# A change to a kernel

A Trainium2 kernel in raw Bass. Each change is traced through the code before it is run; then its result is given, and at the end why.

## The inputs

From the reference program:

~~~python
D_MODEL = 2048
BATCH = 1
SEQ = 512
DEPTH = 1
GLA_HEADS = 4
GLA_DK = 128
GLA_DV = 256
GLA_RANK = 16
GLA_GATE_NORM = 16.0
GLA_CHUNK = 64
SWA_HEADS = 16
SWA_KV_HEADS = 2
SWA_HEAD_DIM = 64
WINDOW = 128
ROPE_THETA = 10000.0
D_FF = 5632
CONV_WIDTH = 3
EPS = 1e-6
NEG_INF = -1e30
GLA_QK_W = GLA_HEADS * GLA_DK
GLA_V_W = GLA_HEADS * GLA_DV
SWA_Q_W = SWA_HEADS * SWA_HEAD_DIM
SWA_KV_W = SWA_KV_HEADS * SWA_HEAD_DIM
MIX_WIDTH = GLA_V_W + SWA_Q_W
IN_SPLITS = (GLA_QK_W, GLA_QK_W, GLA_V_W, GLA_V_W, GLA_RANK, SWA_Q_W, SWA_KV_W, SWA_KV_W)
IN_WIDTH = GLA_QK_W * 2 + GLA_V_W * 2 + GLA_RANK + SWA_Q_W + SWA_KV_W * 2
kernel_name = "hymba_gla_swa_sink_convffn"
_drawn_inputs = setup_inputs
def setup_inputs(seed: int = 0) -> dict:
    key = jax.random.key(seed)
    ks = jax.random.split(key, 18)
    f32 = jnp.float32
    def nrm(k, shape, scale):
        return jax.random.normal(k, shape, dtype=f32) * scale
    x = jax.random.normal(ks[0], (BATCH, SEQ, D_MODEL), dtype=f32)
    offset = jax.random.randint(ks[1], (BATCH, 1), 0, 1024, dtype=jnp.int32)
    positions = offset + jnp.arange(SEQ, dtype=jnp.int32)[None, :]
    return {
        "x": x,
        "positions": positions,
        "attn_norm": 1.0 + nrm(ks[2], (DEPTH, D_MODEL), 0.02),
        "w_in": nrm(ks[3], (DEPTH, D_MODEL, IN_WIDTH), D_MODEL ** -0.5),
        "w_a_up": nrm(ks[4], (DEPTH, GLA_RANK, GLA_QK_W), GLA_RANK ** -0.5),
        "b_a_up": nrm(ks[5], (DEPTH, GLA_QK_W), 0.1),
        "gla_norm": 1.0 + nrm(ks[6], (DEPTH, GLA_DV), 0.02),
        "sinks": nrm(ks[7], (DEPTH, SWA_HEADS), 0.5),
        "w_out": nrm(ks[8], (DEPTH, MIX_WIDTH, D_MODEL), MIX_WIDTH ** -0.5),
        "ffn_norm": 1.0 + nrm(ks[9], (DEPTH, D_MODEL), 0.02),
        "w_gate": nrm(ks[10], (DEPTH, D_MODEL, D_FF), D_MODEL ** -0.5),
        "w_up": nrm(ks[11], (DEPTH, D_MODEL, D_FF), D_MODEL ** -0.5),
        "conv_w": nrm(ks[12], (DEPTH, CONV_WIDTH, D_FF), CONV_WIDTH ** -0.5),
        "conv_b": nrm(ks[13], (DEPTH, D_FF), 0.01),
        "w_down": nrm(ks[14], (DEPTH, D_FF, D_MODEL), D_FF ** -0.5),
        "final_norm": 1.0 + nrm(ks[15], (D_MODEL,), 0.02),
    }
def setup_inputs(seed=0):
    import zlib
    import numpy as np
    out = dict(_drawn_inputs(seed))
    spreads = {}
    factors = {'attn_norm': 3.042,
     'b_a_up': 2.957,
     'gla_norm': 6.344,
     'sinks': 64.0,
     'ffn_norm': 3.981,
     'conv_b': 30.061,
     'final_norm': 7.564}
    for name, (base, spread) in spreads.items():
        noise = np.random.default_rng([zlib.crc32(name.encode()), seed]).standard_normal(out[name].shape)
        drawn = base * np.exp(spread * noise) if base else spread * noise
        out[name] = __import__('jax').numpy.asarray(drawn.astype(out[name].dtype))
    for name, factor in factors.items():
        out[name] = (out[name] * factor).astype(out[name].dtype)
    return out
~~~

## The kernel

This version passes the check below. Parts that the changes do not touch are left out, as marked.

~~~python
from contextlib import ExitStack
import numpy as np
import concourse.bass as bass
from concourse import mybir
F32 = mybir.dt.float32
F32R = mybir.dt.float32r
I32 = mybir.dt.int32
U32 = mybir.dt.uint32
ALU = mybir.AluOpType
ACT = mybir.ActivationFunctionType
AX = mybir.AxisListType
P = 128
SEQ, DM = 512, 2048
TT = SEQ // P
KT = DM // P
NW = 512
QC = 4
GH, DK, DV, RANK, CH = 4, 128, 256, 16, 64
NCH = SEQ // CH
SH, KVH, HD, WIN = 16, 2, 64, 128
THETA, EPS, NEG = 10000.0, 1e-6, -1e30
DFF = 5632
FB = DFF // NW
FT = DFF // P
C_GQ, C_GK, C_GV, C_GG = 0, 512, 1024, 2048
C_GA = 3072
C_SQ = C_GA + RANK
C_SK = C_SQ + SH * HD
SMALL = RANK + 2 * KVH * HD
Q_KQ = 4
Q_REST = Q_KQ + 8
Q_OUT = 36
Q_FFN = Q_OUT + 16
Q_LOOP = Q_FFN + 8
Q_LAST = Q_LOOP + 12 * (FB - 1)
Q_END = Q_LAST + 4
LAST = ((0, 2), (1, 2), (0, 3), (1, 3), (2, 2), (2, 3), (3, 2), (3, 3))
S_PREP = 64
S_GLA = 72
S_KROPE = 84
S_QROPE = (97, 113)
S_SWA = 106
UNITS = KVH * TT * 4
R_ATTN, R_FFN, R_GN, R_BA, R_ALL = 0, 16, 32, 34, 38
TWO_PI = 6.283185307179586
# ... lines 46 to 48 left out
MAGIC = 12582912.0
PI_IN = 3.1415925
Y_ACT = 768
def unit_of(u):
    return u // 16, (u % 16) // 4, 4 * (u // 16) + u % 4
def loaded(q):
    return 16 * (q // 2 + 1) + 32 * min(q // 2 + 1, 2)
def build(nc, x, positions, attn_norm, w_in, w_a_up, b_a_up, gla_norm, sinks, w_out, ffn_norm,
# ... lines 57 to 59 left out
    def place(name, shape, dt=F32, at=None):
        size = 4 * int(np.prod(shape[1:]))
        off = top[0] if at is None else at
        if at is None:
            top[0] += (size + 31) // 32 * 32
        return nc.alloc_sbuf_tensor_at(name, shape, dt, offset=off), off
    raw, _ = place("raw", [P, 2, QC * NW])
    whi, _ = place("whi", [P, 2, QC * NW], F32R)
    wlo, _ = place("wlo", [P, 2, QC * NW], F32R)
    ahi, _ = place("actT_hi", [P, KT, SEQ], F32R)
    alo, _ = place("actT_lo", [P, KT, SEQ], F32R)
# ... lines 71 to 111 left out
    S, _ = place("S", [P, 2, DV])
    sT, _ = place("sT", [P, 2, P])
    on, _ = place("on", [P, 2, DV])
# ... lines 115 to 130 left out
    psA = ctx.enter_context(nc.psum_tensor("psA", [P, 4, 512], F32))
    psB = ctx.enter_context(nc.psum_tensor("psB", [P, 4, 512], F32))
    ps = (psA, psB)
    def sem(name):
        return ctx.enter_context(nc.semaphore(name))
    raw_loaded = [sem(f"raw_loaded{i}") for i in range(2)]
    hi_done, lo_done = sem("hi_done"), sem("lo_done")
    quad_used = sem("quad_used")
    x_loaded = [sem(f"x_loaded{n}") for n in range(4)]
# ... lines 140 to 178 left out
    def pf_after(G):
        return 3 + 4 * G
    def quad(t, slot, width=NW):
        return t[:, slot, 0:QC * width].rearrange("p (c n) -> p c n", c=QC)
    def proj_full(eng, G, f):
        if f < 3:
            before = 0 if isinstance(G, int) and G == 0 else 3 * G - 1
            eng.wait_ge(proj_done, before + f + 1)
        else:
            eng.wait_ge(quad_used, 4 * G + 4)
    def bank_full(eng, g, f, q_last):
        if f < 3:
            eng.wait_ge(bank_done, 3 * g + f + 1)
        else:
            eng.wait_ge(quad_used, q_last + 1)
    block = ctx.enter_context(nc.Block())
    @block.sync
    def _(sp):
        def load(q, src, slot, first=False):
            sp.lower_ap_dma(src)
            if not first:
                sp.wait_ge(lo_done, q - 1)
            sp.dma_start(quad(raw, slot), src).then_inc(raw_loaded[slot], 16)
        def load_narrow(q):
            if q >= 2:
                sp.wait_ge(lo_done, q - 1)
            dst = quad(raw, q % 2, SMALL)
            rows = w_in_r[:, QC * q:QC * q + QC, :]
            for to, col, n in ((0, C_SK, P), (P, C_GA, RANK), (P + RANK, C_SK + P, P)):
                sp.dma_start(dst[:, :, to:to + n], rows[:, :, col:col + n]).then_inc(raw_loaded[q % 2], 16)
# ... lines 209 to 226 left out
        for n, (col, _) in enumerate(groups):
            for j in range(4):
                load(Q_REST + 4 * n + j, w_in_r[:, QC * j:QC * j + QC, col:col + NW], j % 2)
        with sp.Fori(0, 4) as n:
            for j in range(4):
                kt = (8 + QC * j) % KT
                load(Q_OUT + 4 * n + j, w_out_r[:, kt:kt + QC, bass.ts(n, NW)], j % 2)
        for m, w in enumerate((w_gate_r, w_up_r)):
            for j in range(4):
# ... lines 236 to 252 left out
    def _(pool):
        steps = [0]
        def step(ins):
            steps[0] += 1
            ins.then_inc(pool_step, 1)
            pool.wait_ge(pool_step, steps[0])
# ... lines 259 to 279 left out
        def inverse_root(n, val, res):
            pool.wait_ge(ms_ready, n + 1)
            pool.tensor_tensor(res, val, mhalf[:, 0:1], ALU.pow).then_inc(rstd_ready, 1)
        for t in range(TT):
            inverse_root(t, ms[:, t:t + 1], rstd[:, t:t + 1])
        def swa_q_lo(u):
            _, n, tile = unit_of(u)
            pool.wait_ge(q_hi, u + 1)
            for e in range(2):
                rows, other = slice(HD * e, HD * e + HD), slice(HD * (1 - e), HD * (1 - e) + HD)
                ins = pool.tensor_tensor(qs[other, u % 3, e, :], sq[rows, tile, P * n:P * n + P],
                                        qs[rows, u % 3, e, :].bitcast(F32), ALU.subtract)
            ins.then_inc(q_lo, 1)
        for n in range(GH * TT):
# ... lines 294 to 303 left out
        def scale_silu(b):
            for j in range(4):
                pool.wait_ge(silu_done, 4 * b + j + 1)
                pool.tensor_tensor(sg[:, j, :], sg[:, j, :], rB[:, :], ALU.mult).then_inc(silu_scaled, 1)
# ... lines 308 to 311 left out
        pool.wait_ge(gain_loaded, 16)
        def gain(t, n, count):
            pool.wait_ge(sq_sum, count)
            col = slice(NW * n, NW * n + NW)
            pool.tensor_tensor(hres[:, t, col], hres[:, t, col], fgain[:, col], ALU.mult).then_inc(hg_ready, 1)
        for n in range(2):
# ... lines 318 to 325 left out
    def _(act):
        def split_hi(q, slot, n=QC * NW, used=True):
            act.wait_ge(raw_loaded[slot], loaded(q) if isinstance(q, int) else 8 * (q - slot) + 80)
            if used:
                act.wait_ge(quad_used, q - 1)
            act.activation(whi[:, slot, 0:n], raw[:, slot, 0:n], ACT.Copy).then_inc(hi_done, 1)
        def square_sum(t, n, count, j):
            if not isinstance(count, int) or count >= 2:
                act.wait_ge(sq_sum, count - 1)
            act.activation(junk[:, j, :], hres[:, t, NW * n:NW * n + NW], ACT.Square,
                           accum_out=ss[:, t, n:n + 1]).then_inc(sq_sum, 1)
        def u_split_hi(r, ft):
            act.wait_ge(u_turned, KT * r + ft + 1)
            act.activation(ahi[:, (ft, (8 + ft) % KT)[r], :], psB[:, ft % 4, :], ACT.Copy,
                           scale=pc[:, (R_ATTN, R_FFN)[r] + ft:(R_ATTN, R_FFN)[r] + ft + 1]).then_inc(u_hi, 1)
# ... lines 341 to 375 left out
        def gla_square(m):
            act.wait_ge(o_done, m + 1)
            if m >= 2:
                act.wait_ge(o_turned, m - 1)
                act.wait_ge(o_ms, m - 1)
            act.activation(on[:, m % 2, :], psB[:, 2, 0:DV], ACT.Square, accum_out=g_ss[:, m % 2:m % 2 + 1]).then_inc(o_sq, 1)
        def gla_norm_out(m):
            act.wait_ge(o_rstd, m + 1)
            act.activation(on[:, m % 2, :], psB[:, 2, 0:DV], ACT.Copy, scale=g_rs[:, m % 2:m % 2 + 1]).then_inc(o_norm, 1)
        def swa_k_hi():
            act.wait_ge(k_ready, 1)
            act.wait_ge(o_done, GH * TT)
            act.activation(kk_hi[:, :, :], kdup[:, :, :], ACT.Copy).then_inc(k_hi, 1)
        def swa_q_hi(u):
            _, n, tile = unit_of(u)
            act.wait_ge(q_ready, tile + 1)
            if u >= 3:
                act.wait_ge(sc_done, u - 2)
            for e in range(2):
                rows = slice(HD * e, HD * e + HD)
                ins = act.activation(qs[rows, u % 3, e, :], sq[rows, tile, P * n:P * n + P], ACT.Copy)
            ins.then_inc(q_hi, 1)
        def swa_exp(u):
            w = unit_of(u)[1] > 0
            c0 = 0 if w else WIN
            act.wait_ge(negm, u + 1)
            for e in range(2):
                act.activation(prob[:, u % 3, e, c0:], prob[:, u % 3, e, c0:], ACT.Exp,
                               bias=s_small[:, u % 3, 1, e:e + 1], scale=HD ** -0.5,
                               accum_out=s_small[:, u % 3, 3, e:e + 1]).then_inc(p_exp, 1)
            act.wait_ge(sinkm, u + 1)
            act.activation(s_small[:, u % 3, 2, :], s_small[:, u % 3, 2, :], ACT.Exp).then_inc(sink_exp, 1)
        def swa_pT(u):
            a = 0 if unit_of(u)[1] else 2
            act.wait_ge(p_turned, u + 1)
            if u >= 2:
                act.wait_ge(pv_done, u - 1)
            act.activation(pT[:, u % 2, a:, :], psB[:, 2, :].rearrange("p (a q) -> p a q", q=P)[:, a:, :], ACT.Copy)\
               .then_inc(pT_ready, 1)
        def swa_out(u):
            _, n, tile = unit_of(u)
            act.wait_ge(pv_done, u + 1)
            act.activation(sq[:, tile, P * n:P * n + P], psB[:, 3, 0:P], ACT.Copy)\
               .then_inc(so_ready, 1)
        def extras(s):
            m = s - S_GLA
            if 0 <= m < 8 * GH and m % 2 == 1:
                gla_square(m // 2)
                gla_norm_out(m // 2)
            for h in range(GH):
                if 0 <= s - (S_PREP + 8 * h) < 8:
                    gla_prep(h, s - (S_PREP + 8 * h))
            if s == S_SWA - 2:
                swa_k_hi()
                swa_q_hi(0)
                swa_q_hi(1)
            if 2 <= s - S_SWA + 2 < UNITS:
                swa_q_hi(s - S_SWA + 2)
            if 0 <= s - S_SWA - 2 < UNITS:
                swa_pT(s - S_SWA - 2)
            if 0 <= s - S_SWA < UNITS:
                swa_exp(s - S_SWA)
            if 0 <= s - S_SWA - 3 < UNITS:
                swa_out(s - S_SWA - 3)
        def gate_silu_part(g):
            for f in range(4 * g, 4 * g + 4):
                act.wait_ge(g_scaled, f + 1)
                act.activation(gsil[:, f % 4, :], gsil[:, f % 4, :], ACT.Silu).then_inc(gate_silu, 1)
# ... lines 444 to 452 left out
        for n, (_, kind) in enumerate(groups):
            for j in range(4):
                q = Q_REST + 4 * n + j
                if Q_REST < q < Q_OUT - 1:
                    split_hi(q + 1, (j + 1) % 2)
                for s in range(4 * q, 4 * q + 4):
                    if s == 4 * Q_REST + 16 * n + 15 and kind == "v":
                        for f in range(4):
                            proj_full(act, 3 + n, f)
                            act.activation(v[:, f, NW * n:NW * n + NW], psA[:, f, :], ACT.Copy, scale=rstd[:, f:f + 1])\
                               .then_inc(proj_free, 1)
                    extras(s)
        split_hi(Q_OUT, 0)
        gate_silu_part(0)
        act.wait_ge(quad_used, Q_OUT)
        act.wait_ge(so_ready, UNITS)
        def mix_tile(m):
            kt = (8 + m) % KT
            if kt >= 8:
                act.activation(ahi[:, kt, :], sq[:, kt - 8, :], ACT.Copy).then_inc(mix_hi, 1)
            else:
                act.wait_ge(gla_mixed, kt + 1)
                act.activation(ahi[:, kt, :].rearrange("p (t c) -> p t c", t=TT), v[:, :, P * kt:P * kt + P], ACT.Copy)\
                   .then_inc(mix_hi, 1)
        for m in range(KT):
            if m == 4:
                gate_silu_part(1)
            mix_tile(m)
            if m % 4 == 3:
                split_hi(Q_OUT + m // 4 + 1, (m // 4 + 1) % 2)
        def h_square(n, t):
            act.wait_ge(bank_free, 4 * n + t + 1)
            act.wait_ge(sq_sum, 16 + 4 * n + t - 1)
            act.activation(junk[:, t % 2, :], hres[:, t, bass.ts(n, NW)], ACT.Square,
                           accum_out=ss[:, t, bass.ds(n, 1)]).then_inc(sq_sum, 1)
        for t in range(TT):
            h_square(0, t)
        with act.Fori(1, 3) as n:
            for j in range(4):
                split_hi(Q_OUT + 1 + 4 * n + j, (j + 1) % 2)
            for t in range(TT):
                h_square(n, t)
        for ft in range(12):
            u_split_hi(1, ft)
            if ft % 3 == 1:
                split_hi(Q_OUT + 13 + ft // 3, (1 + ft // 3) % 2)
        split_hi(Q_FFN + 1, 1)
        for ft in range(12, KT):
            u_split_hi(1, ft)
        for t in range(TT):
            square_sum(t, 3, 28 + t, t % 2)
        for j in range(2, 4):
            split_hi(Q_FFN + j, j % 2)
        def gate_in(b, j, g):
            act.wait_ge(bank_free, 4 * g + j + 1)
            if not isinstance(b, int) or b or j >= 2:
                act.wait_ge(silu_done, 4 * b + j - 1)
            act.activation(conv[:, j % 2, :], gate[:, j % 2, :], ACT.Identity, scale=cw[:, 2, bass.ds(4 * b + j, 1)],
                           bias=cw[:, 3, bass.ds(4 * b + j, 1)]).then_inc(conv_in, 1)
        def gate_silu_out(b, j):
            act.wait_ge(conv_done, 4 * b + j + 1)
            act.activation(sg[:, j, :], conv[:, j % 2, :], ACT.Silu).then_inc(silu_done, 1)
        def gate_evac(b, g, first=False):
            if not first:
                act.wait_ge(h_lo, 4 * b)
            gate_in(b, 0, g)
            for j in range(4):
                if j < 3:
                    gate_in(b, j + 1, g)
                gate_silu_out(b, j)
        def hidden_hi(b, g):
            for j in range(4):
                act.wait_ge(bank_free, 4 * g + j + 1)
                act.activation(hT_hi[:, j, :], sg[:, j, :], ACT.Copy).then_inc(h_hi, 1)
        split_hi(Q_FFN + 4, 0)
        split_hi(Q_FFN + 5, 1)
        gate_evac(0, 4, first=True)
        for j in range(2, 4):
            split_hi(Q_FFN + 4 + j, j % 2)
        split_hi(Q_LOOP, 0)
        with act.Fori(1, FB) as b:
            q0 = Q_LOOP - 12 + 12 * b
            g0 = 6 * b
            split_hi(q0 + 1, 1)
            hidden_hi(b - 1, g0 - 1)
            for j in range(1, 4):
                split_hi(q0 + j + 1, (j + 1) % 2)
            split_hi(q0 + 5, 1)
            gate_evac(b, g0)
            for j in range(5, 12):
                split_hi(q0 + j + 1, (j + 1) % 2)
        hidden_hi(FB - 1, 6 * FB - 1)
        for n in range(4):
            if n < 3:
                split_hi(Q_LAST + n + 1, (n + 1) % 2)
            if 1 <= n < 3:
                for t in range(TT):
                    act.wait_ge(bank_free, 24 * FB + 4 * (n - 1) + t + 1)
                    square_sum(t, n - 1, 32 + 4 * (n - 1) + t, t % 2)
        def y_part(t):
            act.wait_ge(rstd_ready, 2 * TT + t + 1)
            act.wait_ge(hg_ready, 2 * TT + t + 1)
            act.activation(hres[:, t, 0:Y_ACT], hres[:, t, 0:Y_ACT], ACT.Copy, scale=rstd[:, t:t + 1]).then_inc(y_act, 1)
        for k, (t, n) in enumerate(LAST):
            act.wait_ge(bank_free, 24 * FB + 8 + k + 1)
            square_sum(t, n, 40 + k, k % 2)
            if k == 3:
                y_part(0)
            if k >= 3 and n == 3:
                y_part(t)
    @block.vector
    def _(dve):
        setups = [0]
        def step(ins):
            setups[0] += 1
            ins.then_inc(setup_step, 1)
            dve.wait_ge(setup_step, setups[0])
        def split_lo(q, slot, n=QC * NW):
            dve.wait_ge(hi_done, q + 1)
            dve.tensor_tensor(wlo[:, slot, 0:n], raw[:, slot, 0:n], whi[:, slot, 0:n].bitcast(F32), ALU.subtract)\
               .then_inc(lo_done, 1)
        def mean_square(r, t, count, with_diag=True):
            dve.wait_ge(sq_sum, count)
            dve.tensor_reduce(ms[:, t:t + 1], ss[:, t, :], AX.X, ALU.add).then_inc(ms_step, 1)
            dve.wait_ge(ms_step, TT * r + t + 1)
            dve.tensor_scalar(ms[:, t:t + 1], ms[:, t:t + 1], 1.0 / DM, EPS, ALU.mult, ALU.add).then_inc(ms_ready, 1)
        def make_diag(r, t):
            dve.wait_ge(rstd_ready, TT * r + t + 1)
            if r:
                dve.wait_ge(rb_done, r)
            dve.tensor_scalar(diag[:, t, :], ident[:, :], rstd[:, t:t + 1], None, ALU.mult).then_inc(diag_ready, 1)
        def u_split_lo(r, ft):
            g = (R_ATTN, R_FFN)[r] + ft
            dve.wait_ge(u_hi, KT * r + ft + 1)
            to = (ft, (8 + ft) % KT)[r]
            dve.scalar_tensor_tensor(out=alo[:, to, :], in0=psB[:, ft % 4, :], scalar=pc[:, g:g + 1],
                                     in1=ahi[:, to, :].bitcast(F32), op0=ALU.mult, op1=ALU.subtract).then_inc(u_lo, 1)
        def spread_rstd(r):
            dve.wait_ge(rb_done, r + 1)
            dve.tensor_copy(rB[:, :], psB[:, 0, :]).then_inc(rb_ready, 1)
        dve.wait_ge(rows_turned, 3)
        dve.tensor_copy(pc[:, :], psA[:, 0, 0:R_ALL]).then_inc(cols_ready, 1)
        dve.tensor_copy(cw[:, :, :], psA[:, 0, 64:64 + 4 * FT].rearrange("p (a f) -> p a f", a=4)).then_inc(cols_ready, 1)
        dve.wait_ge(cols_ready, 2)
        for ft in range(KT):
            u_split_lo(0, ft)
            if ft == 0:
                split_lo(0, 0, QC * SMALL)
            if ft == 3:
                split_lo(1, 1, QC * SMALL)
            if ft in (8, 12):
                split_lo(ft // 4, ft // 4 % 2, QC * SMALL)
        split_lo(4, 0)
        for t in range(TT):
            mean_square(0, t, 12 + t + 1)
        for t in range(TT):
            make_diag(0, t)
        def gla_prep(h, k):
            kh, qh = kq[:, h, :], kq[:, 4 + h, :]
            if k == 0:
                dve.wait_ge(z_abs, h + 1)
                if h >= 1:
                    dve.wait_ge(e_neg, h)
                dve.tensor_scalar(t2[:, :], psB[:, 0, :], pc[:, R_BA + h:R_BA + h + 1], 0.0, ALU.add, ALU.min).then_inc(z_min, 1)
            if k == 1:
                dve.wait_ge(z_min, h + 1)
                dve.wait_ge(z_ln, h + 1)
                dve.tensor_tensor(t2[:, :], t2[:, :], t1[:, :], ALU.subtract).then_inc(z_la, 1)
                dve.wait_ge(z_la, h + 1)
                dve.tensor_tensor_scan(bc[:, :], keep[:, :], t2[:, :], 0.0, ALU.mult, ALU.add).then_inc(bcum, 1)
            if k == 2:
                dve.wait_ge(bcum, h + 1)
                if h >= 1:
                    dve.wait_ge(kd_turned, h)
                b3 = bc[:, :].rearrange("p (n c) -> p n c", c=CH)
                dve.tensor_tensor(t3[:, :].rearrange("p (n c) -> p n c", c=CH),
                                  b3[:, :, CH - 1:CH].broadcast_to([P, NCH, CH]), b3, ALU.subtract).then_inc(to_last, 1)
            if k == 3:
                dve.wait_ge(e_pos, h + 1)
                dve.scalar_tensor_tensor(out=qh, in0=qh, scalar=DK ** -0.5, in1=t1[:, :], op0=ALU.mult, op1=ALU.mult).then_inc(q_e, 1)
                dve.wait_ge(e_last, h + 1)
                dve.tensor_tensor(t3[:, :], t3[:, :], kh, ALU.mult).then_inc(k_d, 1)
                dve.wait_ge(e_neg, h + 1)
                dve.tensor_tensor(kh, kh, t2[:, :], ALU.mult).then_inc(k_e, 1)
        def gla_scores(m):
            dve.wait_ge(st_done, m + 1)
            if m >= 2:
                dve.wait_ge(gla_mm, m - 1)
            dve.copy_predicated(sT[:, m % 2, :], gla_mask[:, :].bitcast(U32), psB[:, 1, 0:P])\
               .then_inc(st_ready, 1)
        def gla_state(h, n):
            if n == 7:
                return
            kv = psB[:, 3, 0:DV]
            new = S[:, (n + 1) % 2, :]
            dve.wait_ge(kv_done, 7 * h + n + 1)
            if n == 0:
                if h >= 1:
                    dve.wait_ge(o_done, TT * h)
                dve.tensor_copy(new, kv).then_inc(s_ready, 1)
            else:
                dve.wait_ge(e_dec, h + 1)
                dve.wait_ge(s_ready, 7 * h + n)
                dve.scalar_tensor_tensor(out=new, in0=S[:, n % 2, :], scalar=dec[:, h % 2, n:n + 1], in1=kv,
                                         op0=ALU.mult, op1=ALU.add).then_inc(s_ready, 1)
        def gla_ms(m):
            dve.wait_ge(o_sq, m + 1)
            if m >= 2:
                dve.wait_ge(o_rstd, m - 1)
            dve.tensor_scalar(g_ms[:, m % 2:m % 2 + 1], g_ss[:, m % 2:m % 2 + 1], 1.0 / DV, EPS, ALU.mult, ALU.add).then_inc(o_ms, 1)
        def gla_out(m):
            h, c = m // TT, m % TT
            dve.wait_ge(o_turned, m + 1)
            for j in range(2):
                ins = dve.tensor_scalar(v[:, c, DV * h + P * j:DV * h + P * j + P], psB[:, 0, P * j:P * j + P],
                                        pc[:, R_GN + j:R_GN + j + 1], None, ALU.mult)
            ins.then_inc(o_ready, 1)
# ... lines 670 to 683 left out
        def swa_k_lo():
            dve.wait_ge(k_hi, 1)
            dve.tensor_tensor(kk_lo[:, :, :], kdup[:, :, :], kk_hi[:, :, :].bitcast(F32), ALU.subtract).then_inc(k_lo, 1)
        def swa_max(u):
            i, n, tile = unit_of(u)
# ... lines 689 to 697 left out
            dve.wait_ge(mx_done, 2 * u + 2)
            hs = slice(2 * tile, 2 * tile + 2)
            dve.scalar_tensor_tensor(out=k[:, 1, :], in0=k[:, 0, :], scalar=-HD ** -0.5, in1=nsink[:, hs],
                                     op0=ALU.mult, op1=ALU.min).then_inc(negm, 1)
            dve.wait_ge(negm, u + 1)
            dve.tensor_tensor(k[:, 2, :], sink_b[:, hs], k[:, 1, :], ALU.add).then_inc(sinkm, 1)
        def swa_norm(u):
            c0 = 0 if unit_of(u)[1] else WIN
            k = s_small[:, u % 3, :, :]
            dve.wait_ge(p_exp, 2 * u + 2)
            dve.wait_ge(sink_exp, u + 1)
            dve.tensor_tensor(k[:, 3, :], k[:, 3, :], k[:, 2, :], ALU.add).then_inc(den, 1)
            dve.wait_ge(den, u + 1)
            dve.reciprocal(k[:, 4, :], k[:, 3, :]).then_inc(rden, 1)
            dve.wait_ge(rden, u + 1)
            for e in range(2):
                ins = dve.tensor_scalar(prob[:, u % 3, e, c0:], prob[:, u % 3, e, c0:], k[:, 4, e:e + 1], None, ALU.mult)
            ins.then_inc(p_ready, 1)
        def extras(s):
            m = s - S_GLA
            if 0 <= m < 8 * GH:
                gla_state(m // 8, m % 8)
            if -1 <= m < 8 * GH - 1 and m % 2 == 1:
                gla_scores((m + 1) // 2)
            if 0 <= m < 8 * GH and m % 2 == 1:
                gla_ms(m // 2)
            if 0 <= m - 2 < 8 * GH and m % 2 == 1:
                gla_out((m - 2) // 2)
            if 0 <= s - S_SWA < UNITS:
                swa_max(s - S_SWA)
            for h in range(GH):
                if 0 <= s - (S_PREP + 8 * h) < 8:
                    gla_prep(h, s - (S_PREP + 8 * h))
            k = s - S_KROPE
            if k == 0:
                dve.wait_ge(proj_free, 1)
                dve.wait_ge(trig_ready, 2)
                rope(kraw[:, :], 0)
            if k == 1:
                ins = rope(kraw[:, :], 1)
                rope_steps[0] += 1
                ins.then_inc(rope_step, 1)
                dve.wait_ge(rope_step, rope_steps[0])
                for i in range(KVH):
                    for a in range(0, P, HD):
                        ins = dve.tensor_copy(kdup[a:a + HD, i, :], kraw[HD * i:HD * i + HD, :])
                ins.then_inc(k_ready, 1)
            for g in range(2):
                k = s - S_QROPE[g]
                if 0 <= k < 8:
                    f = 4 * g + k // 2
                    if k == 0:
                        dve.wait_ge(proj_free, pf_after(4 + g + 1))
                    if k % 2 == 0:
                        if f:
                            dve.wait_ge(q_ready, f)
                        rope(sq[:, f, :], 0)
                    else:
                        rope(sq[:, f, :], 1).then_inc(q_ready, 1)
        for m in range(2):
            proj_full(dve, 0, (1, 3)[m])
            both = psA[:, 1 + m, 0:2 * (RANK + P)].rearrange("p (t n) -> p t n", t=2)
            r = rstd[:, 2 * m:2 * m + 2].rearrange("p (t o) -> p t o", o=1)
            dve.tensor_tensor(atok[:, 2 * m:2 * m + 2, :], both[:, :, 0:RANK], r.broadcast_to([P, 2, RANK]), ALU.mult).then_inc(a_ready, 1)
            dve.tensor_tensor(sv[:, 2 * m:2 * m + 2, :], both[:, :, RANK:], r.broadcast_to([P, 2, P]), ALU.mult).then_inc(proj_free, 1)
        spread_rstd(0)
        proj_full(dve, 0, 0)
        dve.wait_ge(rb_ready, 1)
        dve.tensor_tensor(kraw[:, :], psA[:, 0, :], rB[:, :], ALU.mult).then_inc(proj_free, 1)
        split_lo(5, 1)
        dve.wait_ge(a_turned, 1)
        dve.tensor_copy(alow[:, :], psB[0:RANK, 1, :]).then_inc(alow_ready, 1)
        dve.wait_ge(small_loaded, 64)
        step(dve.tensor_scalar(ang[:, :], posb[:, :], trig_sb[:, 0:1], None, ALU.mult))
        step(dve.tensor_scalar(turns[:, :], ang[:, :], 1.0 / TWO_PI, MAGIC, ALU.mult, ALU.add))
        step(dve.tensor_scalar(turns[:, :], turns[:, :], -MAGIC, None, ALU.add))
        for part in (TP1, TP2, TP3):
            step(dve.scalar_tensor_tensor(out=ang[:, :], in0=turns[:, :], scalar=-part, in1=ang[:, :],
                                          op0=ALU.mult, op1=ALU.add))
        dve.tensor_scalar(ang[:, :], ang[:, :], PI_IN, -PI_IN, ALU.min, ALU.max).then_inc(sin_in, 1)
        dve.tensor_scalar(nsink[:, :], sink_b[:, :], -1.0, None, ALU.mult).then_inc(trig_ready, 1)
        dve.wait_ge(sin_out, 2)
        step(dve.scalar_tensor_tensor(out=cosT[:, :], in0=cosT[:, :], scalar=-2.0, in1=cosT[:, :],
                                      op0=ALU.mult, op1=ALU.mult))
        dve.tensor_scalar(cosT[:, :], cosT[:, :], 1.0, None, ALU.add).then_inc(trig_ready, 1)
        with dve.Fori(0, 2) as i:
            for j in range(1, 4):
                split_lo(Q_KQ + 1 + 4 * i + j, (j + 1) % 2)
            for f in range(4):
                proj_full(dve, i + 1, f)
                dve.tensor_tensor(kq[:, bass.ds(4 * i + f, 1), :].rearrange("p a s -> p (a s)"), psA[:, f, :], rB[:, :],
                                  ALU.mult).then_inc(proj_free, 1)
            split_lo(Q_KQ + 5 + 4 * i, 1)
        def gate_scale(g, f):
            proj_full(dve, 7 + g, f)
            if g:
                dve.wait_ge(gla_mixed, f + 1)
            else:
                dve.wait_ge(o_turned, GH * TT)
            dve.tensor_tensor(gsil[:, f, :], psA[:, f, :], rB[:, :], ALU.mult).then_inc(g_scaled, 1)
        def mix_gate(f):
            dve.wait_ge(gate_silu, f + 1)
            tile = v[:, :, P * f:P * f + P]
            dve.tensor_tensor(tile, tile, gsil[:, f % 4, :].rearrange("p (t c) -> p t c", t=TT), ALU.mult).then_inc(gla_mixed, 1)
        def evacuate(n, kind, f0, f1):
            for f in range(f0, f1):
                if kind == "sq":
                    proj_full(dve, 3 + n, f)
                    dve.tensor_tensor(sq[:, 4 * (n - 2) + f, :], psA[:, f, :], rB[:, :], ALU.mult).then_inc(proj_free, 1)
                elif n == 4:
                    gate_scale(0, f)
        for n, (_, kind) in enumerate(groups):
            for j in range(4):
                q = Q_REST + 4 * n + j
                for s in range(4 * q, 4 * q + 4):
                    if 0 <= s - S_SWA - 1 < UNITS:
                        swa_norm(s - S_SWA - 1)
                    if s == S_SWA - 1:
                        swa_k_lo()
                    if Q_REST < q < Q_OUT - 1 and s == 4 * q:
                        split_lo(q + 1, (j + 1) % 2)
                    last = s == 4 * Q_REST + 16 * n + 15
                    if last:
                        cut = 3 if s < S_SWA else 2
                        evacuate(n, kind, 0, cut)
                    extras(s)
                    if last:
                        evacuate(n, kind, cut, 4)
        split_lo(Q_OUT, 0)
        for f in range(4):
            mix_gate(f)
        def mix_tile(m):
            kt = (8 + m) % KT
            dve.wait_ge(mix_hi, m + 1)
            if kt >= 8:
                dve.tensor_tensor(alo[:, kt, :], sq[:, kt - 8, :], ahi[:, kt, :].bitcast(F32), ALU.subtract).then_inc(mix_lo, 1)
            else:
                dve.tensor_tensor(alo[:, kt, :].rearrange("p (t c) -> p t c", t=TT), v[:, :, P * kt:P * kt + P],
                                  ahi[:, kt, :].bitcast(F32).rearrange("p (t c) -> p t c", t=TT), ALU.subtract).then_inc(mix_lo, 1)
        mix_tile(0)
        mix_tile(1)
        gate_scale(1, 0)
        gate_scale(1, 1)
        mix_tile(2)
        gate_scale(1, 2)
        gate_scale(1, 3)
        mix_tile(3)
        split_lo(Q_OUT + 1, 1)
        for m in range(4, KT):
            if m < 8:
                mix_gate(m)
            mix_tile(m)
            if m % 4 == 3:
                split_lo(Q_OUT + m // 4 + 1, (m // 4 + 1) % 2)
        def add_h(t, col, g, q_last, b):
            bank_full(dve, g, t, q_last)
            dve.tensor_tensor(hres[:, t, col], hres[:, t, col], ps[b][:, t, :], ALU.add).then_inc(bank_free, 1)
        def add_group(n):
            for t in range(TT):
                dve.wait_ge(x_back[t], 16)
                add_h(t, bass.ts(n, NW), n, Q_OUT + 4 * n + 3, 1)
        add_group(0)
        with dve.Fori(1, 3) as n:
            for j in range(4):
                split_lo(Q_OUT + 1 + 4 * n + j, (j + 1) % 2)
            add_group(n)
        for ft in range(12):
            u_split_lo(1, ft)
            if ft % 3 == 1:
                split_lo(Q_OUT + 13 + ft // 3, (1 + ft // 3) % 2)
        for t in range(TT):
            add_h(t, slice(3 * NW, DM), 3, Q_OUT + 15, 0)
        split_lo(Q_FFN + 1, 1)
        for ft in range(12, KT):
            u_split_lo(1, ft)
        for t in range(TT):
            mean_square(1, t, 16 + 12 + t + 1)
        split_lo(Q_FFN + 2, 0)
        for t in range(TT):
            make_diag(1, t)
        spread_rstd(1)
        split_lo(Q_FFN + 3, 1)
        def gate_evac(b, g, q_last):
            def scale(j):
                bank_full(dve, g, j, q_last)
                if not isinstance(b, int) or j >= 2:
                    dve.wait_ge(conv_done, 4 * b + j - 1)
                dve.tensor_tensor(gate[:, j % 2, :], psA[:, j, :], rB[:, :], ALU.mult).then_inc(bank_free, 1)
            scale(0)
            for j in range(4):
                if j < 3:
                    scale(j + 1)
                tap = bass.ds(4 * b + j, 1)
                dve.wait_ge(conv_in, 4 * b + j + 1)
                dve.scalar_tensor_tensor(out=conv[:, j % 2, 1:], in0=gate[:, j % 2, 0:SEQ - 1], scalar=cw[:, 1, tap],
                                         in1=conv[:, j % 2, 1:], op0=ALU.mult, op1=ALU.add).then_inc(conv_mid, 1)
                dve.wait_ge(conv_mid, 4 * b + j + 1)
                dve.scalar_tensor_tensor(out=conv[:, j % 2, 2:], in0=gate[:, j % 2, 0:SEQ - 2], scalar=cw[:, 0, tap],
                                         in1=conv[:, j % 2, 2:], op0=ALU.mult, op1=ALU.add).then_inc(conv_done, 1)
        def up_evac(b, g, q_last):
            def low(j):
                dve.wait_ge(h_hi, 4 * b + j + 1)
                dve.tensor_tensor(hT_lo[:, j, :], sg[:, j, :], hT_hi[:, j, :].bitcast(F32), ALU.subtract).then_inc(h_lo, 1)
            for j in range(4):
                bank_full(dve, g, j, q_last)
                dve.wait_ge(silu_scaled, 4 * b + j + 1)
                dve.tensor_tensor(sg[:, j, :], sg[:, j, :], psB[:, j, :], ALU.mult).then_inc(bank_free, 1)
                if j >= 1:
                    low(j - 1)
            low(3)
        def down_evac(n, g, q_last, b):
            for t in range(TT):
                add_h(t, slice(NW * n, NW * n + NW), g, q_last, b)
        split_lo(Q_FFN + 4, 0)
        split_lo(Q_FFN + 5, 1)
        gate_evac(0, 4, Q_FFN + 3)
        for j in range(2, 4):
            split_lo(Q_FFN + 4 + j, j % 2)
        split_lo(Q_LOOP, 0)
        with dve.Fori(1, FB) as b:
            q0 = Q_LOOP - 12 + 12 * b
            g0 = 6 * b
            split_lo(q0 + 1, 1)
            up_evac(b - 1, g0 - 1, q0 - 1)
            for j in range(1, 4):
                split_lo(q0 + j + 1, (j + 1) % 2)
            split_lo(q0 + 5, 1)
            gate_evac(b, g0, q0 + 3)
            for n in range(4):
                split_lo(q0 + 6 + n, n % 2)
                down_evac(n, g0 + 1 + n, q0 + 4 + n, 1 - n % 2)
            for j in range(9, 12):
                split_lo(q0 + j + 1, (j + 1) % 2)
        up_evac(FB - 1, 6 * FB - 1, Q_LAST - 1)
        for n in range(4):
            if n < 3:
                split_lo(Q_LAST + n + 1, (n + 1) % 2)
            if n < 2:
                down_evac(n, 6 * FB + n, Q_LAST + n, n % 2)
        def y_part(t):
            dve.wait_ge(rstd_ready, 2 * TT + t + 1)
            dve.wait_ge(hg_ready, 2 * TT + t + 1)
            dve.tensor_scalar(hres[:, t, Y_ACT:3 * NW], hres[:, t, Y_ACT:3 * NW], rstd[:, t:t + 1], None, ALU.mult)\
               .then_inc(y_ready, 1)
            dve.scalar_tensor_tensor(out=hres[:, t, 3 * NW:], in0=hres[:, t, 3 * NW:], scalar=rstd[:, t:t + 1],
                                     in1=fgain[:, 3 * NW:], op0=ALU.mult, op1=ALU.mult).then_inc(y_ready, 1)
        dve.wait_ge(gain_loaded, 16)
        for k, (t, n) in enumerate(LAST):
            col = slice(NW * n, NW * n + NW)
            dve.wait_ge(last_done, k + 1)
            dve.tensor_tensor(hres[:, t, col], hres[:, t, col], ps[n % 2][:, t, :], ALU.add).then_inc(bank_free, 1)
            if k == 3:
                mean_square(2, 0, 40 + k)
            if n == 3 and k >= 3:
                mean_square(2, t, 40 + k + 1)
            if k == 3:
                y_part(0)
            if n == 3 and k >= 3:
                y_part(t)
    @block.tensor
    def _(pe):
        def three(dst, a, b, first, last):
            pe.matmul(dst, a[0], b[0], start=first, stop=False, skip_group_check=True)
            pe.matmul(dst, a[0], b[1], start=False, stop=False, skip_group_check=True)
            return pe.matmul(dst, a[1], b[0], start=False, stop=last, skip_group_check=True)
        def weights(slot, c, a, n, width=NW):
            return tuple(quad(w, slot, width)[:, c, a:a + n] for w in (whi, wlo))
        def acts(k, a=0, n=SEQ):
            return ahi[:, k, a:a + n], alo[:, k, a:a + n]
        def feature_major(bank, slot, c, k, first, last):
            for f in range(4):
                yield f, lambda f=f: three(bank[:, f, :], weights(slot, c, P * f, P), acts(k), first, last)
        def token_major(bank, slot, c, lhs, first, last):
            for t in range(TT):
                yield t, lambda t=t: three(bank[:, t, :], lhs(t), weights(slot, c, 0, NW), first, last)
        def turn_u(r, ft):
            if ft >= 4:
                pe.wait_ge(u_lo, KT * r + ft - 3)
            if r == 0 and ft % 4 == 0:
                pe.wait_ge(x_loaded[ft // 4], 16)
            for t in range(TT):
                ins = pe.transpose(psB[:, ft % 4, P * t:P * t + P], hres[:, t, P * ft:P * ft + P], ident[:, :])
            ins.then_inc(u_turned, 1)
        def spread_rstd(r):
            pe.wait_ge(u_lo, KT * r + KT)
            pe.wait_ge(diag_ready, TT * r + TT)
            for t in range(TT):
                ins = pe.matmul(psB[:, 0, P * t:P * t + P], ones[:, :], diag[:, t, :], start=True, stop=True)
            ins.then_inc(rb_done, 1)
        pe.wait_ge(ident_ready, 2)
# ... lines 988 to 996 left out
        for k in range(KT):
            q, c = k // QC, k % QC
            if c == 0:
                pe.wait_ge(lo_done, q + 1)
            pe.wait_ge(u_lo, k + 1)
            first, last = k == 0, k == KT - 1
# ... lines 1003 to 1005 left out
            for t in range(TT):
                n = (RANK + P) * (t % 2)
                ins = three(psA[:, 1 + t // 2, n:n + RANK + P], acts(k, P * t, P), weights(q % 2, c, P, RANK + P, SMALL),
                            first and t % 2 == 0, last)
                if last and t == 1:
                    ins.then_inc(proj_done, 1)
            if c == QC - 1:
# ... lines 1013 to 1017 left out
        for t in range(TT):
            ins = pe.matmul(psB[0:RANK, 1, P * t:P * t + P], atok[:, t, :], ident[:, :], start=True, stop=True)
        ins.then_inc(a_turned, 1)
        def group(q0, bank, kind, done, free=None, extras=None, ready=None, kts=range(KT)):
            for j in range(4):
                pe.wait_ge(lo_done, q0 + j + 1)
                for c in range(QC):
                    n = QC * j + c
# ... lines 1026 to 1028 left out
                    for f in range(4):
                        if first and free:
                            free(f)
                        if kind == "token":
                            ins = three(bank[:, f, :], acts(k, P * f, P), weights(j % 2, c, 0, NW), first, last)
                        else:
                            ins = three(bank[:, f, :], weights(j % 2, c, P * f, P), acts(k), first, last)
                        if last and f < 3:
                            ins.then_inc(done, 1)
                    if c == QC - 1:
# ... lines 1039 to 1041 left out
        def turns_before(s):
            return max(0, (s - (S_GLA + 3) + 1) // 2)
        def gla_prep(h, k, s):
            if k == 0:
# ... lines 1046 to 1048 left out
                else:
                    pe.wait_ge(kd_ready, h)
                    if turns_before(s):
                        pe.wait_ge(o_ready, turns_before(s))
                pe.matmul(psB[:, 0, :], wau[:, DK * h:DK * h + DK], alow[:, :], start=True, stop=True).then_inc(z_done, 1)
            if k == 4:
                pe.wait_ge(k_d, h + 1)
# ... lines 1056 to 1060 left out
        def gla_scores(m):
            h, c = m // TT, m % TT
            pe.wait_ge(k_e, h + 1)
            pe.wait_ge(q_e, h + 1)
            if m == 0:
                pe.wait_ge(masks_ready, 4)
            if m >= 1:
                pe.wait_ge(st_ready, m)
            pe.matmul(psB[:, 1, 0:P], kq[:, h, P * c:P * c + P], kq[:, 4 + h, P * c:P * c + P],
                      start=True, stop=True).then_inc(st_done, 1)
        def gla_step(h, n):
            c, b, m = n // 2, n % 2, TT * h + n // 2
            vt = v[:, c, DV * h:DV * h + DV]
            o = psB[:, 2, 0:DV]
            if b == 0:
                pe.wait_ge(st_ready, m + 1)
                if m >= 1:
                    pe.wait_ge(o_norm, m)
                ins = pe.matmul(o, sT[:, m % 2, :], vt, start=True, stop=False, skip_group_check=True)
            if n >= 1:
                pe.wait_ge(s_ready, 7 * h + n)
                ins = pe.matmul(o[CH * b:CH * b + CH, :], kq[:, 4 + h, CH * n:CH * n + CH], S[:, n % 2, :],
                                start=False, stop=True, skip_group_check=True)
            if b == 0:
                ins.then_inc(gla_mm, 1)
            else:
                ins.then_inc(o_done, 1)
            if n < 7:
                pe.wait_ge(kd_ready, h + 1)
                if h + n:
                    pe.wait_ge(s_ready, 7 * h + n)
                rows = slice(CH * b, CH * b + CH)
                pe.matmul(psB[:, 3, 0:DV], kdT[rows, h % 2, c, :], v[rows, c, DV * h:DV * h + DV],
                          start=True, stop=True).then_inc(kv_done, 1)
        def gla_turn(m, s):
            pe.wait_ge(o_norm, m + 1)
            pe.wait_ge(z_min, min(GH, (s - S_PREP) // 8 + 1))
            pe.wait_ge(kd_ready, min(GH, (s - S_PREP - 4) // 8 + 1))
            if m >= 1:
                pe.wait_ge(o_ready, m)
            for j in range(2):
                ins = pe.transpose(psB[:, 0, P * j:P * j + P], on[:, m % 2, P * j:P * j + P], ident[:, :])
            ins.then_inc(o_turned, 1)
        def swa_scores(u):
# ... lines 1105 to 1114 left out
            for e in range(2):
                rows = slice(HD * e, HD * e + HD)
                pe.matmul(psB[:, e, c0:256], qs[:, u % 3, e, :], kk_hi[:, i, a:P * n + P],
                          start=True, stop=False, skip_group_check=True)
                ins = pe.matmul(psB[:, e, c0:256], qs[rows, u % 3, e, :], kk_lo[rows, i, a:P * n + P],
                                start=False, stop=True, skip_group_check=True)
            ins.then_inc(sc_done, 1)
        def swa_turn(u):
            a = 0 if unit_of(u)[1] else 1
            pe.wait_ge(p_ready, u + 1)
            if u >= 1:
                pe.wait_ge(pT_ready, u)
            for kt in range(a, 2):
                for e in range(2):
                    ins = pe.transpose(psB[:, 2, P * (2 * kt + e):P * (2 * kt + e) + P], prob[:, u % 3, e, P * kt:P * kt + P],
                                       ident[:, :])
            ins.then_inc(p_turned, 1)
        def swa_pv(u):
            i, n, _ = unit_of(u)
            a = 0 if n else 1
            pe.wait_ge(pT_ready, u + 1)
            if u >= 1:
                pe.wait_ge(so_ready, u)
            for e in range(2):
                for kt in range(a, 2):
                    ins = pe.matmul(psB[HD * e:HD * e + HD, 3, 0:P],
                                    sv[:, n - 1 + kt, HD * i:HD * i + HD], pT[:, u % 2, 2 * kt + e, :],
                                    start=(kt == a), stop=(kt == 1))
            ins.then_inc(pv_done, 1)
        def extras(s):
# ... lines 1145 to 1148 left out
            if 0 <= m < 8 * GH:
                gla_step(m // 8, m % 8)
            if -1 <= m < 8 * GH - 1 and m % 2 == 1:
                gla_scores((m + 1) // 2)
            if 0 <= m - 2 < 8 * GH and m % 2 == 1:
                gla_turn((m - 2) // 2, s)
            u = s - S_SWA
            if 0 <= u < UNITS:
                swa_scores(u)
# ... lines 1158 to 1163 left out
        for n, (_, kind) in enumerate(groups):
            group(Q_REST + 4 * n, psA, "token" if kind == "v" else "feature", proj_done,
                  free=(lambda f: pe.wait_ge(g_scaled, f + 1)) if n == 5 else
                       (lambda f: pe.wait_ge(proj_free, pf_after(1 + n) + f + 1)), extras=extras)
        order = [(8 + n) % KT for n in range(KT)]
        pe.wait_ge(so_ready, UNITS)
        group(Q_OUT, psB, "token", bank_done, ready=lambda k: pe.wait_ge(mix_lo, k + 1), kts=order)
        with pe.Fori(1, 3) as n:
            group(Q_OUT + 4 * n, psB, "token", bank_done, free=lambda f: pe.wait_ge(bank_free, 4 * n + f - 3), kts=order)
        def turn_h(s):
            n = s - 4 * (Q_OUT + 12)
            if n == 0:
                pe.wait_ge(bank_free, 12)
            if n < 12:
                turn_u(1, n)
        pe.wait_ge(g_scaled, 8)
        group(Q_OUT + 12, psA, "token", bank_done, kts=order, extras=turn_h)
        def down(n, q, bank, b, g, free=True):
            pe.wait_ge(lo_done, q + 1)
            for c in range(QC):
                pe.wait_ge(h_lo, 4 * b + c + 1)
                for t in range(TT):
                    if c == 0:
                        pe.wait_ge(bank_free, 4 * (g - 2) + t + 1)
                    ins = three(bank[:, t, :], (hT_hi[:, c, P * t:P * t + P], hT_lo[:, c, P * t:P * t + P]),
                                weights(n % 2, c, 0, NW), c == 0, c == QC - 1)
                    if c == QC - 1 and t < 3:
                        ins.then_inc(bank_done, 1)
            ins.then_inc(quad_used, 1)
        def freed(g):
            return lambda f: pe.wait_ge(bank_free, 4 * (g - 2) + f + 1)
        def last_h(s):
            n = s - 4 * Q_FFN
            if n == 0:
                pe.wait_ge(bank_free, 16)
            if n < 4:
                turn_u(1, 12 + n)
            if n == 9:
                spread_rstd(1)
# ... lines 1203 to 1215 left out
        for k, (t, n) in enumerate(LAST):
            pe.wait_ge(lo_done, Q_LAST + n + 1)
            pe.wait_ge(bank_free, 24 * FB + 4 * (n - 2) + t + 1)
            for c in range(QC):
# ... lines 1220 to 1223 left out
_INS = ["x", "positions", "attn_norm", "w_in", "w_a_up", "b_a_up", "gla_norm", "sinks", "w_out", "ffn_norm",
        "w_gate", "w_up", "conv_w", "conv_b", "w_down", "final_norm"]
def kernel(**inputs):
# ... lines 1227 to 1232 left out
    for name in _INS:
        a = _np.ascontiguousarray(inputs[name])
        arrays[f"in_{name}"] = a
        args.append(nc.dram_tensor(f"in_{name}", a.shape, _mybir.dt.from_np(a.dtype), kind="ExternalInput").ap())
    half = HD // 2
    part = _np.arange(P)
    freq = (THETA ** (-(part % half).astype(_np.float32) / _np.float32(half))).astype(_np.float32)
    sign = _np.where(part % HD < half, 1.0, -1.0).astype(_np.float32)
    arrays["trig"] = _np.ascontiguousarray(_np.stack([freq, sign], axis=1))
    args.append(nc.dram_tensor("trig", (P, 2), _mybir.dt.float32, kind="ExternalInput").ap())
    args.append(nc.dram_tensor("out", (1, SEQ, DM), _mybir.dt.float32, kind="ExternalOutput").ap())
# ... lines 1244 to 1247 left out
~~~

## The check

Each version is built for the chip and then run in the instruction-level simulator with its race detector on. The run must end, and the outputs must be finite and agree with the reference within bounds. A version can fail by a data race, a semaphore race, a deadlock, NaN or inf, wrong values, a read of memory that it has not written, or a refusal by the build. The simulator fills memory that was never written with NaN and refuses most reads of bytes that still belong to an earlier tile.

## Change 1, to the kernel above

~~~diff
--- before.py
+++ after.py
@@ -571,7 +571,13 @@
             dve.wait_ge(hi_done, q + 1)
             dve.tensor_tensor(wlo[:, slot, 0:n], raw[:, slot, 0:n], whi[:, slot, 0:n].bitcast(F32), ALU.subtract)\
                .then_inc(lo_done, 1)
-        def mean_square(r, t, count, with_diag=True):
+        def split_half_lo(q, slot, half):
+            dve.wait_ge(hi_done, q + 1)
+            cols = slice(QC * NW // 2 * half, QC * NW // 2 * (half + 1))
+            ins = dve.tensor_tensor(wlo[:, slot, cols], raw[:, slot, cols], whi[:, slot, cols].bitcast(F32), ALU.subtract)
+            if half:
+                ins.then_inc(lo_done, 1)
+        def mean_square(r, t, count):
             dve.wait_ge(sq_sum, count)
             dve.tensor_reduce(ms[:, t:t + 1], ss[:, t, :], AX.X, ALU.add).then_inc(ms_step, 1)
             dve.wait_ge(ms_step, TT * r + t + 1)
@@ -814,8 +820,11 @@
                         swa_norm(s - S_SWA - 1)
                     if s == S_SWA - 1:
                         swa_k_lo()
-                    if Q_REST < q < Q_OUT - 1 and s == 4 * q:
-                        split_lo(q + 1, (j + 1) % 2)
+                    if Q_REST < q < Q_OUT - 1:
+                        if q < S_SWA // 4 and s == 4 * q:
+                            split_lo(q + 1, (j + 1) % 2)
+                        if q >= S_SWA // 4 and s - 4 * q in (1, 2):
+                            split_half_lo(q + 1, (j + 1) % 2, s - 4 * q - 1)
                     last = s == 4 * Q_REST + 16 * n + 15
                     if last:
                         cut = 3 if s < S_SWA else 2
~~~

### Trace

1. Diff by hunk.
 - Hunk 1 adds `split_half_lo(q, slot, half)`. It waits on `hi_done`, touches half the columns of `raw`, `whi` and `wlo`, and increments `lo_done` only for `half` = 1. The unused `with_diag` parameter leaves `mean_square`.
 - Hunk 2 changes the vector engine's main loop. For q from `S_SWA // 4` up, the whole `split_lo(q + 1, ...)` at s = 4q becomes two halves at s = 4q+1 and s = 4q+2.

2. Names and shapes. `QC * NW // 2` is 1024, so half 0 covers 0:1024 and half 1 covers 1024:2048. Together they cover the 2048 columns of the old `split_lo` exactly. The operands are the same SBUF tensors in the same dtypes, so the instruction form does not change. Every printed `mean_square` call passes three arguments, so the dropped parameter has no printed user.

3. Which quads change. `S_SWA // 4` = 106 // 4 = 26.
 - q = 13..25 still write quads 14..26 whole, the last at s = 100.
 - q = 26 writes quad 27 in slot 1 at s = 105 and 106.
 - A middle trip, q = 30, writes quad 31 in slot 1 at s = 121 and 122.
 - The last, q = 34, writes quad 35 in slot 1 at s = 137 and 138.
 - Q_OUT = 36 is still split after the loop.
 
 The index `s - 4 * q - 1` gives 0, then 1. No quad is skipped or doubled.

4. Count of `lo_done`. After quad 26 the count is 27. Half 0 adds nothing and half 1 makes it 28. PE's `pe.wait_ge(lo_done, q0 + j + 1)` for quad 27 asks for 28. For quad 35 it asks for 36, reached at s = 138. `split_lo(Q_OUT, 0)` then makes 37. Only the vector engine increments this semaphore, so no other increment can satisfy a wait early.

5. Can PE read half 0 of `wlo` before it lands? Half 0 carries no increment, and other vector instructions stand between the halves: `extras(4q+1)` and `swa_norm`. The Trainium skill (DVE perf modes) says the next op does not start until the pipe has emptied, and its TensorE page calls the VectorE queue strict FIFO. The same material warns that this does not make a same-engine read-after-write safe. No vector instruction reads these `wlo` bytes, however, and the increment is attached to half 1, which is an engine instruction several instructions later. Its completion therefore covers half 0 for PE.

6. Overwrite of `wlo`. Quad 27 reuses the slot of quad 25. Both halves wait for `hi_done` >= 28. The scalar engine gives that increment only after `act.wait_ge(quad_used, q - 1)` with q = 27, that is 26, so quads 0..25 are consumed. Half 0 has this wait itself and does not lean on half 1. The same chain holds for quad 35: `hi_done` 36 follows `quad_used` 34, covering quads up to 33.

7. Overwrite of `raw` and `whi`. The reload of quad 29 into slot 1 waits for `lo_done` >= 28, which is now given by half 1 of quad 27, after both halves have read. The next `split_hi` into that slot, quad 29, needs `raw_loaded` for quad 29 and hence the same increment. Both buffers stay protected.

8. Did the old wait at s = 4q order anything else? It implied `quad_used` >= q before `extras(4q)`. Some of the instructions that lose it are examined here.
 - s = 104: the GLA state and score calls end at s = 103. The remaining work is `rope(sq[:, 3, :], 1)`, the continuation of a sequence begun at s = 97. Its body is left out.
 - s = 105: `swa_k_lo` waits for `k_hi`, which the scalar engine issues after `o_done` 16. That covers PE's last GLA product by itself.
 - s = 105: `gla_out(15)` waits for `o_turned` 16, PE's last transpose of that work. It also comes after half 0.
 - `swa_norm` waits for `p_exp` and `sink_exp`, which belong to its own unit. At s = 4q it preceded the old split anyway.
 - `swa_max` has its opening lines left out. It runs at all residues of s, and units cycle modulo 3 against quads modulo 4. The visible `s_small` reuse is covered against the scalar engine by the earlier unit's `p_exp` and `sink_exp` waits.
 - Evacuations at s = 111 and 127 now follow a later `hi_done` wait than before, and each has `proj_full`.

9. Does the later `lo_done` close a wait cycle? PE starts quad q+1 only after the vector engine reaches s = 4q+2. To get there the vector engine needs `extras(4q)`, `extras(4q+1)` and the `swa_norm` calls at s = 4q+1 and 4q+2.
 - At q = 27, `extras(109)` runs `swa_max(3)`, fed by `swa_scores(3)` in PE's `extras(109)`, inside quad 27.
 - `swa_norm(3)` at s = 110 needs `swa_exp(3)`, which the scalar engine runs at s = 109 after `negm` 4, given by the vector engine at s = 109.
 
 None of these is in quad 28. PE's turn and product calls are dispatched in left-out lines. The scalar engine's `swa_pT(s - S_SWA - 2)` pairs with a turn no later than s = u+108, and `p_ready` for u is given at s = u+107, before any split of that s.

10. The scalar engine side. `hi_done` for quad 28 comes at its quad 27 start, after its `extras(107)`. That needs `negm` 2 from the vector engine at s = 107 and PE work up to s = 107, all before the vector engine's half at s = 109. Its load waits for `lo_done` 27, given at s = 100. For the Q rotations, `swa_q_hi(16)` at s = 120 needs `q_ready` 5 from s = 114. `swa_q_hi(19)` at s = 123 needs `q_ready` 8 from s = 120. Both lie behind.

11. Group borders. Evacuation of n = 3 at s = 111 waits for `quad_used` 28, that is, quad 27 finished. Of `lo_done`, quad 27 needs only 28, from s = 106. PE's next group waits for `proj_free`, given at s = 111, and for `lo_done` 29, given at s = 110. No cycle forms. At q = 35 there is no split, and quad 35 was ready at s = 138, before PE's first use of it at s = 140.

12. Weighing. Values are identical, counts match, and the increment moves later without crossing work that needs the next quad. The riskiest new access is the unsignalled first-half write to `wlo`. It is closed against old readers by its own `dve.wait_ge(hi_done, q + 1)`, and for new readers by `ins.then_inc(lo_done, 1)` on the second half. The residue is the left-out parts of `swa_max`, `rope` and PE `extras`. The forecast is a pass.

Verdict before the run: it passes the check (chance of passing: 93 in 100).

### Result

The version passed the check.

## Why change 1 passed

A near version failed with a data race:

~~~text
RaceCondition: Single-core race (core 0)
READ(raw_49) without proper synchronization with prior op WRITE(raw_49) that updates raw_loaded1 to 304, but this READ only waited on raw_loaded1 >= 288. The prior op is SDMA packets on HWDGE queue of SP (qSPDynamicHW) engines 0,1,2,3,4,5,6,7,8,9,10,11,12,13,14,15 (#49 on engine 0).
Prior Instruction I-219 :  SP DMACopy wait:S[lo_done]>=28 out=[dt.float32@raw_49_set+2048:[[4096, 128], [512, 4], [1, 512]]] in=[dt.float32@in_w_in_set+2238464:[[4368, 128], [559104, 4], [1, 512]]] queue=qSPDynamicHW mode=Copy oob_is_err=True cce_op=AluOpType.bypass single_packet=False ant_dge_precooked=True  update:S[raw_loaded1]+=16
[cut]
~~~

From that version to this one:

~~~diff
--- before.py
+++ after.py
@@ -822,7 +822,7 @@
                         swa_k_lo()
                     if Q_REST < q < Q_OUT - 1:
-                        if s < S_SWA - 1 and s == 4 * q:
+                        if q < S_SWA // 4 and s == 4 * q:
                             split_lo(q + 1, (j + 1) % 2)
-                        if s > S_SWA - 1 and s - 4 * q in (1, 2):
+                        if q >= S_SWA // 4 and s - 4 * q in (1, 2):
                             split_half_lo(q + 1, (j + 1) % 2, s - 4 * q - 1)
                     last = s == 4 * Q_REST + 16 * n + 15
~~~

The easy place to break is the handover at q = 26, where `S_SWA - 1` = 105 falls inside the quad. `if q < S_SWA // 4 and s == 4 * q` and `if q >= S_SWA // 4 and s - 4 * q in (1, 2)` both test q, so each quad takes exactly one form. Quad 27 is split at s = 105 and 106, and its only `lo_done` increment, the 28th, rides on half 1, after both halves.

The near version tested s. At s = 104, `s < S_SWA - 1` admitted the whole `split_lo` of quad 27, making `lo_done` 28. At s = 105, `s > S_SWA - 1` was false. At s = 106 it was true, so half 1 read quad 27's `raw` a second time and incremented again.

The message fits: the DMA waiting on `lo_done>=28` is the load of quad 29 into slot 1 (`loaded(29)` = 304), while `loaded(27)` = 288. The reader is likely that half 1 at s = 106; the cut message does not name it. The deciding rule comes from the code: `load` takes `lo_done` >= q - 1 as proof that the slot's readers are finished, so nothing may read quad 27's `raw` after the 28th increment.

On a chip. No chip run of this version is shown, and a pass in the simulator leaves that open.

The trace in hindsight. The forecast was right. Steps 3, 4 and 7 decided it: one form per quad, `lo_done` 28 only at s = 106, and the reload of quad 29 held behind it. Recounted, these hold, as do 36 at s = 138 and 37 after the loop.

Step 5 is false for q = 26 in "other vector instructions stand between the halves: `extras(4q+1)` and `swa_norm`". There the first `swa_norm` runs at s = 107, so only `extras(105)`, with `gla_out(15)`, lies between. The increment on half 1 still comes last.

Step 8 on `rope` and `swa_max`, and step 9 on PE's turn and product calls, rested on left-out lines. The result settles for the simulator that the later splits cause no race or deadlock there.

To carry over. When one instruction is split into parts and the choice between old and new form depends on a loop position, enumerate the steps around the threshold: where the waits count one increment per buffer, each buffer must get exactly one form, with its single semaphore increment after its last read.
